# A change to a kernel

A Trainium2 kernel in Tile for eight cores. Each change is traced through the code before it is run; then its result is given, and at the end why.

## The inputs

From the reference program:

~~~python
D_MODEL = 1024
BATCH = 1
SEQ = 512
DEPTH = 2
HEAD_DIM = 64
ROPE_THETA = 10000.0
EPS = 1e-6
Q_BLOCK = 128
A_HEADS = 4
MOBA_BLOCK = 256
MOBA_TOPK = 3
B_HEADS = 8
B_KV_HEADS = 2
WINDOW = 128
C_HEADS = 4
C_HALF = HEAD_DIM // 2
N_BRANCH = 3
D_FF = 2816
CONV_W = 3
A_W = A_HEADS * HEAD_DIM
B_QW = B_HEADS * HEAD_DIM
B_KVW = B_KV_HEADS * HEAD_DIM
C_W = C_HEADS * HEAD_DIM
IN_SIZES = (A_W, A_W, A_W, B_QW, B_KVW, B_KVW, C_W, C_W, C_W, N_BRANCH * D_MODEL)
IN_COLS = sum(IN_SIZES)
SPLIT_POINTS = tuple(np.cumsum(IN_SIZES)[:-1].tolist())
kernel_name = "hybrid_moba_swa_diff_convglu"
_drawn_inputs = setup_float32
def setup_float32(seed: int = 0) -> dict:
    key = jax.random.key(0)
    ks = jax.random.split(key, 24)
    n = jax.random.normal
    f32 = jnp.float32
    def gain(k, shape):
        return 1.0 + 0.02 * n(k, shape, f32)
    return {
        "x": n(ks[0], (BATCH, SEQ, D_MODEL), f32),
        "attn_norm": gain(ks[1], (DEPTH, D_MODEL)),
        "w_in": n(ks[2], (DEPTH, D_MODEL, IN_COLS), f32) * D_MODEL ** -0.5,
        "qn_a": gain(ks[3], (DEPTH, HEAD_DIM)),
        "kn_a": gain(ks[4], (DEPTH, HEAD_DIM)),
        "qn_b": gain(ks[5], (DEPTH, HEAD_DIM)),
        "kn_b": gain(ks[6], (DEPTH, HEAD_DIM)),
        "sinks": 0.5 * n(ks[7], (DEPTH, B_HEADS), f32),
        "qn_c": gain(ks[8], (DEPTH, C_HALF)),
        "kn_c": gain(ks[9], (DEPTH, C_HALF)),
        "lam_q1": 0.1 * n(ks[10], (DEPTH, C_HALF), f32),
        "lam_k1": 0.1 * n(ks[11], (DEPTH, C_HALF), f32),
        "lam_q2": 0.1 * n(ks[12], (DEPTH, C_HALF), f32),
        "lam_k2": 0.1 * n(ks[13], (DEPTH, C_HALF), f32),
        "subln": gain(ks[14], (DEPTH, HEAD_DIM)),
        "w_pa": n(ks[15], (DEPTH, A_W, D_MODEL), f32) * A_W ** -0.5,
        "w_pb": n(ks[16], (DEPTH, B_QW, D_MODEL), f32) * B_QW ** -0.5,
        "w_pc": n(ks[17], (DEPTH, C_W, D_MODEL), f32) * C_W ** -0.5,
        "w_out": n(ks[18], (DEPTH, D_MODEL, D_MODEL), f32) * D_MODEL ** -0.5,
        "mlp_norm": gain(ks[19], (DEPTH, D_MODEL)),
        "w_up": n(ks[20], (DEPTH, D_MODEL, 2 * D_FF), f32) * D_MODEL ** -0.5,
        "conv_w": 0.5 * n(ks[21], (DEPTH, CONV_W, 2 * D_FF), f32),
        "conv_b": 0.01 * n(ks[22], (DEPTH, 2 * D_FF), f32),
        "w_down": n(ks[23], (DEPTH, D_FF, D_MODEL), f32) * D_FF ** -0.5,
    }
def setup_float32(seed=0):
    import zlib
    import numpy as np
    out = dict(_drawn_inputs(seed))
    spreads = {}
    factors = {'qn_a': 8.0,
     'kn_a': 8.0,
     'qn_b': 8.0,
     'kn_b': 8.0,
     'sinks': 200.0,
     'qn_c': 5.146,
     'kn_c': 4.636,
     'subln': 4.746,
     'mlp_norm': 3.711,
     'conv_b': 6.311}
    for name, (base, spread) in spreads.items():
        noise = np.random.default_rng([zlib.crc32(name.encode()), seed]).standard_normal(out[name].shape)
        drawn = base * np.exp(spread * noise) if base else spread * noise
        out[name] = __import__('jax').numpy.asarray(drawn.astype(out[name].dtype))
    for name, factor in factors.items():
        out[name] = (out[name] * factor).astype(out[name].dtype)
    return out
def setup_inputs():
    return {k: jnp.asarray(v).astype(jnp.bfloat16) for k, v in setup_float32(0).items()}
~~~

## The kernel

This version passes the check below.

~~~python
import math
import concourse.bass as bass
import numpy as np
from concourse import mybir
ALU = mybir.AluOpType
AF = mybir.ActivationFunctionType
AX = mybir.AxisListType
BF = mybir.dt.bfloat16
F16 = mybir.dt.float16
F32 = mybir.dt.float32
I32 = mybir.dt.int32
D = 1024
S = 512
NL = 2
FF = 2816
FL = FF // 8
HS = S // 2
EPS = 1e-6
NEG = -1e30
CORES = [list(range(8))]
MT = [(0, 128), (128, 128), (256, 96)]
QK = 384
def input_shard_spec():
    c8 = ("core_a", "core_b", "hbm")
    return {
        "x": (None, None, c8),
        "attn_norm": (None, c8),
        "mlp_norm": (None, c8),
        "w_pa": (None, None, c8),
        "w_pb": (None, None, c8),
        "w_pc": (None, None, c8),
        "w_out": (None, None, c8),
        "w_down": (None, c8, None),
    }
def _rope_table():
    out = np.zeros((S, 144), np.float32)
    pos = np.arange(S, dtype=np.float32)[:, None]
    for dim, o in ((64, 0), (32, 96)):
        h = dim // 2
        inv = (1.0 / (np.float32(10000.0) ** (np.arange(0, dim, 2, dtype=np.float32) / np.float32(dim)))).astype(np.float32)
        ang = (pos * inv[None, :]).astype(np.float32)
        out[:, o:o + h] = np.cos(ang)
        out[:, o + h:o + 2 * h] = -np.sin(ang)
        out[:, o + 2 * h:o + 3 * h] = np.sin(ang)
    return out
def _core_tables():
    sel = np.zeros((8, 128, 64), np.float16)
    mask = np.zeros((8, 128, 256), np.float32)
    for r in range(8):
        p = r % 2
        for j in range(64):
            sel[r, 64 * p + j, j] = 1.0
        q = np.array([c * 128 + 64 * p + j for c in range(2) for j in range(64)])
        mask[r] = np.where(np.arange(256)[None, :] <= q[:, None], 0.0, NEG)
    return sel, mask
def _band_mask():
    j = np.arange(128)[:, None]
    k = np.arange(128)[None, :]
    prev = np.where(k > j, 0.0, NEG)
    own = np.where(k <= j, 0.0, NEG)
    return np.concatenate([prev, own], axis=1).astype(np.float32)
def kernel(tc, ins, outs):
    nc = tc.nc
    out = outs[0]
    V, A, T, G = nc.vector, nc.scalar, nc.tensor, nc.gpsimd
    rope_d = nc.inline_tensor(_rope_table(), name="rope_tab")
    sel_np, mask_np = _core_tables()
    sel_d = nc.inline_tensor(sel_np, name="sel_tab")
    cmask_d = nc.inline_tensor(mask_np, name="cmask_tab")
    bmask_d = nc.inline_tensor(_band_mask(), name="bmask_tab")
    id_d = nc.inline_tensor(np.eye(128, dtype=np.float32), name="id_tab")
    with (
        tc.sbuf_pool(name="const", bufs=1) as cp,
        tc.sbuf_pool(name="wts", bufs=1) as wp,
        tc.sbuf_pool(name="slots", bufs=1) as sp,
        tc.sbuf_pool(name="heads", bufs=2) as dp2,
        tc.sbuf_pool(name="work", bufs=2) as kp,
        tc.psum_pool(name="psmm", bufs=2) as pmm,
        tc.psum_pool(name="psu", bufs=3) as psu,
        tc.psum_pool(name="psa", bufs=2) as psa,
        tc.psum_pool(name="pso", bufs=1) as pso,
    ):
        xin = cp.tile([128, 4, 128], BF, name="xin")
        nc.sync.dma_start(out=xin[:], in_=ins["x"][0].rearrange("(c p) d -> p c d", p=128))
        id32 = cp.tile([128, 128], F32, name="id32")
        nc.scalar.dma_start(out=id32[:], in_=id_d[:, :])
        grow = cp.tile([4, 128], BF, name="grow")
        nc.scalar.dma_start(out=grow[0:2, :], in_=ins["attn_norm"][:, :])
        nc.scalar.dma_start(out=grow[2:4, :], in_=ins["mlp_norm"][:, :])
        ropeb = cp.tile([128, 4, 144], F32, name="ropeb")
        nc.gpsimd.dma_start(out=ropeb[:], in_=rope_d[:, :].rearrange("(c p) e -> p c e", p=128))
        bmask = cp.tile([128, 256], F32, name="bmask")
        nc.gpsimd.dma_start(out=bmask[:], in_=bmask_d[:, :])
        pid = nc.sync.partition_id()
        half = nc.sync.snap(pid // 2)
        quad = nc.sync.snap(pid // 4)
        prow = cp.tile([1, NL, 577], BF, name="prow")
        def load_params(eng, lst):
            for nm, o, n in lst:
                eng.dma_start(out=prow[:, :, o:o + n], in_=ins[nm][:, :].unsqueeze(0))
        load_params(nc.scalar, (("qn_b", 0, 64), ("qn_a", 64, 64), ("kn_b", 128, 64), ("kn_a", 192, 64),
                                ("qn_c", 256, 32), ("kn_c", 320, 32)))
        W = [{}, {}]
        pend = []
        def w3(l):
            return ins["w_in"][l].rearrange("(k p) c -> p k c", p=128)
        def piece(l, key, dst, src, first):
            pend.append((l, key, dst, src, first))
        def feed(hold, n=1):
            for _ in range(min(n, len(pend))):
                l, key, dst, src, first = pend.pop(0)
                if hold is not None:
                    V.tensor_copy(first, hold)
                nc.sync.dma_start(out=dst, in_=src)
        def flush(l, key, hold):
            while any(p[0] == l and p[1] == key for p in pend):
                feed(hold)
        def load_qkv(l):
            wi = w3(l)
            W[l]["qkv"] = wq = wp.tile([128, 8, 576], BF, name="wq")
            B0, C0 = 768, 1536
            for dst, off in ((0, pid * 64 + B0), (64, half * 64), (128, quad * 64 + (B0 + 512)), (192, half * 64 + 256),
                             (256, half * 64 + C0), (320, half * 64 + (C0 + 256)), (384, quad * 64 + (B0 + 640)),
                             (448, half * 64 + 512), (512, half * 64 + (C0 + 512))):
                piece(l, "qkv", wq[:, :, dst:dst + 64], wi[:, :, bass.ds(off, 64)], wq[0:1, 0, dst:dst + 1])
        def load_gates(l):
            W[l]["g"] = wg = wp.tile([128, 8, 3, 128], BF, name="wg")
            for b in range(3):
                for k in range(0, 8, 4):
                    piece(l, "g", wg[:, k:k + 4, b, :], w3(l)[:, k:k + 4, bass.ds(pid * 128 + (2304 + b * 1024), 128)], wg[0:1, k, b, 0:1])
        def load_proj(l):
            W[l]["p"] = wpj = wp.tile([128, 8, 128], BF, name="wpj")
            piece(l, "p", wpj[0:64, :, :], ins["w_pb"][l].rearrange("(h p) c -> p h c", p=64), wpj[0:1, 0, 0:1])
            piece(l, "p", wpj[64:128, 0:4, :], ins["w_pa"][l].rearrange("(h p) c -> p h c", p=64), wpj[64:65, 0, 0:1])
            piece(l, "p", wpj[64:128, 4:8, :], ins["w_pc"][l].rearrange("(h p) c -> p h c", p=64), wpj[64:65, 4, 0:1])
        def load_out(l):
            W[l]["o"] = wo = wp.tile([128, 8, 128], BF, name="wo")
            wi = ins["w_out"][l].rearrange("(k p) c -> p k c", p=128)
            for k in range(0, 8, 4):
                piece(l, "o", wo[:, k:k + 4, :], wi[:, k:k + 4, :], wo[0:1, k, 0:1])
        def load_mlp(l):
            W[l]["u"] = wu = wp.tile([128, 8, 704], BF, name="wu")
            wui = ins["w_up"][l].rearrange("(k p) c -> p k c", p=128)
            for g in range(2):
                for k in range(0, 8, 4):
                    piece(l, "u", wu[:, k:k + 4, g * FL:(g + 1) * FL], wui[:, k:k + 4, bass.ds(pid * FL + g * FF, FL)], wu[0:1, k, g * FL:g * FL + 1])
            W[l]["d"] = wd = wp.tile([128, 3, 1024], BF, name="wd")
            for m in range(3):
                o, n = MT[m]
                piece(l, "d", wd[0:n, m, :], ins["w_down"][l, o:o + n, :], wd[0:1, m, 0:1])
        load_qkv(0)
        feed(None, 9)
        for o in (288, 352):
            V.tensor_copy(prow[:, :, o:o + 32], prow[:, :, o - 32:o])
        for l in range(NL):
            W[l]["cw"] = cw = cp.tile([4, 704], BF, name=f"cw{l}")
        sel = cp.tile([128, 64], F16, name="sel")
        amask = cp.tile([128, 512], F32, name="amask")
        def late_loads():
            load_params(nc.sync, (("lam_q1", 384, 32), ("lam_q2", 416, 32), ("lam_k1", 448, 32), ("lam_k2", 480, 32), ("subln", 512, 64)))
            nc.sync.dma_start(out=prow[:, :, 576:577], in_=ins["sinks"][:, bass.ds(pid, 1)].unsqueeze(0), allow_slow_non_contiguous=True)
            nc.sync.dma_start(out=sel[:], in_=sel_d[bass.ds(pid, 1), :, :].rearrange("o p f -> (o p) f"))
            nc.sync.dma_start(out=amask[:, 256:512], in_=cmask_d[bass.ds(pid, 1), :, :].rearrange("o p f -> (o p) f"))
        def load_cw(l):
            cw = W[l]["cw"]
            for hh in range(2):
                nc.sync.dma_start(out=cw[0:3, hh * FL:(hh + 1) * FL], in_=ins["conv_w"][l, :, bass.ds(pid * FL + hh * FF, FL)])
                nc.sync.dma_start(out=cw[3:4, hh * FL:(hh + 1) * FL], in_=ins["conv_b"][l:l + 1, bass.ds(pid * FL + hh * FF, FL)])
        id16 = cp.tile([128, 128], F16, name="id16")
        V.tensor_copy(id16[:], id32[:])
        idb = cp.tile([128, 128], BF, name="idb")
        V.tensor_copy(idb[:], id32[:])
        onesb = cp.tile([128, 128], BF, name="onesb")
        V.memset(onesb[:], 1.0)
        cq = cp.tile([128, 8], F32, name="cq")
        V.memset(cq[:, 0:4], 1.0 / 64)
        V.memset(cq[:, 4:8], 1.0 / 32)
        mhalf = cp.tile([128, 2], F32, name="mhalf")
        V.memset(mhalf[:], -0.5)
        gps = pmm.tile([128, 512], F32, name="mm")
        T.matmul(gps[:, 0:4], grow[0:4, :], idb[0:4, 0:4], start=True, stop=True)
        gn = cp.tile([128, 4], F32, name="gn")
        V.tensor_copy(gn[:], gps[:, 0:4])
        COS, SIN, SUB, NSINK, SINK, NLAM = [], [], [], [], [], []
        def prep_params(l, engs):
            gb = cp.tile([128, QK], F32, name="gb")
            pb = pmm.tile([128, 512], F32, name="mm")
            T.matmul(pb[:, 0:384], onesb[0:1, :], prow[:, l, 0:384], start=True, stop=True)
            V.tensor_scalar(gb[:, 0:128], pb[:, 0:128], 0.125, None, ALU.mult)
            V.tensor_copy(gb[:, 128:256], pb[:, 128:256])
            V.tensor_scalar(gb[:, 256:320], pb[:, 256:320], 32.0 ** -0.5, None, ALU.mult)
            V.tensor_copy(gb[:, 320:384], pb[:, 320:384])
            cos = cp.tile([128, 4, QK], F32, name="cos")
            sin = cp.tile([128, 4, QK], F32, name="sin")
            g64 = gb[:, 0:256].rearrange("p (g h e) -> p g h e", h=2, e=32)
            g32 = gb[:, 256:384].rearrange("p (g h e) -> p g h e", h=2, e=16)
            COS.append(cos)
            SIN.append(sin)
            for c in range(4):
                yield
                E = engs[c]
                co = cos[:, c, 0:256].rearrange("p (g e) -> p g e", e=32)
                E.tensor_tensor(co, gb[:, 0:256].rearrange("p (g e) -> p g e", e=32),
                                ropeb[:, c, 0:32].unsqueeze(1).to_broadcast([128, 8, 32]), ALU.mult)
                co = cos[:, c, 256:384].rearrange("p (g e) -> p g e", e=16)
                E.tensor_tensor(co, gb[:, 256:384].rearrange("p (g e) -> p g e", e=16),
                                ropeb[:, c, 96:112].unsqueeze(1).to_broadcast([128, 8, 16]), ALU.mult)
                s64 = sin[:, c, 0:256].rearrange("p (g h e) -> p g h e", h=2, e=32)
                s32 = sin[:, c, 256:384].rearrange("p (g h e) -> p g h e", h=2, e=16)
                for h in range(2):
                    E.tensor_tensor(s64[:, :, h, :], g64[:, :, 1 - h, :],
                                    ropeb[:, c, 32 + 32 * h:64 + 32 * h].unsqueeze(1).to_broadcast([128, 4, 32]), ALU.mult)
                    E.tensor_tensor(s32[:, :, h, :], g32[:, :, 1 - h, :],
                                    ropeb[:, c, 112 + 16 * h:128 + 16 * h].unsqueeze(1).to_broadcast([128, 4, 16]), ALU.mult)
        def prep_rest(l):
            pb = pmm.tile([128, 512], F32, name="mm")
            T.matmul(pb[:, 0:128], onesb[0:1, :], prow[:, l, 384:512], start=True, stop=True)
            lamr = cp.tile([128, 128], F32, name="lamr")
            V.tensor_copy(lamr[:], pb[:, 0:128])
            T.matmul(pb[:, 128:193], onesb[0:1, :], prow[:, l, 512:577], start=True, stop=True)
            li = 0.8 - 0.6 * math.exp(-0.3 * l)
            sub = cp.tile([128, 64], F32, name="sub")
            V.tensor_scalar(sub[:], pb[:, 128:192], 1.0 - li, None, ALU.mult)
            sink = cp.tile([128, 2], F32, name="sink")
            V.tensor_copy(sink[:, 0:1], pb[:, 192:193])
            V.tensor_scalar(sink[:, 1:2], pb[:, 192:193], -1.0, None, ALU.mult)
            lp = cp.tile([128, 64], F32, name="lp")
            V.tensor_tensor(lp[:], lamr[:, 0:64], lamr[:, 64:128], ALU.mult)
            ls = cp.tile([128, 4], F32, name="ls")
            V.tensor_reduce(ls[:, 0:2], lp[:].rearrange("p (a b) -> p a b", b=32), AX.X, ALU.add)
            A.activation(ls[:, 2:4], ls[:, 0:2], AF.Exp)
            nlam = cp.tile([128, 1], F32, name="nlam")
            V.tensor_scalar(nlam[:], ls[:, 3:4], ls[:, 2:3], -li, ALU.subtract, ALU.add)
            SUB.append(sub)
            SINK.append(sink)
            NLAM.append(nlam)
        CWT, DIAG = [], []
        def prep_conv(l):
            cps = pmm.tile([128, 512], F32, name="mm")
            cwt = dp2.tile([128, 6, 4], F32, name="cwt")
            dg = dp2.tile([128, 6, 3, 128], F16, name="dg")
            for m in range(6):
                o, n = MT[m % 3]
                o += FL * (m // 3)
                T.matmul(cps[0:n, m * 4:m * 4 + 4], W[l]["cw"][0:4, o:o + n], idb[0:4, 0:4], start=True, stop=True)
            for g in range(2):
                A.activation(cwt[:, 3 * g:3 * g + 2, :], cps[:, 12 * g:12 * g + 8].rearrange("p (m j) -> p m j", j=4), AF.Copy)
                A.activation(cwt[0:96, 3 * g + 2, :], cps[0:96, 12 * g + 8:12 * g + 12], AF.Copy)
            CWT.append(cwt)
            DIAG.append(dg)
            for m in (0, 3, 1, 4, 2, 5):
                yield
                n = MT[m % 3][1]
                for j in range(3):
                    V.tensor_scalar(dg[0:n, m, j, :], id16[0:n, :], cwt[0:n, m, j:j + 1], None, ALU.mult)
        def rsqrt(y, v, n, tag, iters=2):
            V.tensor_scalar(y.bitcast(I32), v.bitcast(I32), -0.5, 1597463007.0, ALU.mult, ALU.add)
            t = kp.tile([128, 16], F32, name=f"nt_{tag}")
            for _ in range(iters):
                V.tensor_tensor(t[:, 0:n], y, y, ALU.mult)
                V.scalar_tensor_tensor(t[:, 0:n], t[:, 0:n], -0.5, v, ALU.mult, ALU.mult)
                V.scalar_tensor_tensor(y, t[:, 0:n], 1.5, y, ALU.add, ALU.mult)
        slots = {}
        shared = []
        for l in range(NL):
            for hf in range(2):
                for nm, shp, dt in (("x1", [128, 8, HS], F16), ("s1", [128, 8, 2], F32), ("y", [128, 8, HS], F16),
                                    ("m", [128, 8, HS], F16), ("x2", [128, 8, HS], F16), ("s2", [128, 8, 2], F32),
                                    ("r", [128, 8, HS], F16)):
                    if l == 0:
                        t = sp.tile(shp, dt, name=f"{nm}_{hf}")
                        shared.append(t[:])
                    else:
                        t = slots[nm, 0, hf]
                    slots[nm, l, hf] = t
        for hf in range(2):
            t = sp.tile([128, 2, 1024], BF, name=f"of_{hf}")
            slots["of", 0, hf] = t
            shared.append(t[:])
        xres = []
        xps = psa.tile([128, 4, 128], BF, name="a")
        for c in range(4):
            T.transpose(xps[:, c, :], xin[:, c, :], idb[:])
        for hf in range(2):
            t = cp.tile([128, HS], F32, name=f"xa{hf}")
            V.tensor_copy(t[:], xps[:, 2 * hf:2 * hf + 2, :].rearrange("p c d -> p (c d)"))
            xres.append(t)
        with tc.collective(replica_groups=CORES, shared_outs=shared, sems=30) as cc:
            sem_it = iter(cc.sems)
            def gather(key, src, ns=2500, **pat):
                dst = slots[key]
                sem = next(sem_it)
                if not pat:
                    pat = {"repeat": "R p f -> S p R f"}
                inc = cc.remote_dma_broadcast_einops(dst[:], src, remote_sem=sem, **pat)
                if ns is None:
                    return lambda t: cc.wait_inc(sem, inc, acquire=[dst[:]])
                cc.wait_inc(sem, inc, acquire=[dst[:]])
                return dst
            def norm_send(l, which, hf, xr):
                gi = l + (0 if which == 1 else 2)
                xg = kp.tile([128, HS], F16, name="xg")
                V.tensor_scalar(xg[:], xr[:], gn[:, gi:gi + 1], None, ALU.mult)
                gather((f"x{which}", l, hf), xg[:])
                sq = kp.tile([128, HS], BF, name="sqx")
                A.activation(sq[:], xr[:], AF.Square)
                return sq, xg
            def sum_send(l, which, hf, sq):
                ps = pmm.tile([128, 512], F32, name="mm")
                for c in range(2):
                    T.matmul(ps[:, c:c + 1], sq[:, c * 128:(c + 1) * 128], onesb[:, 0:1], start=True, stop=True)
                st = kp.tile([128, 2], F32, name="stx")
                V.tensor_copy(st[:], ps[:, 0:2])
                gather((f"s{which}", l, hf), st[:])
            def row_scale(l, which, hf):
                s = slots[f"s{which}", l, hf]
                v = kp.tile([128, 2], F32, name=f"rv{which}")
                V.tensor_reduce(v[:], s[:].rearrange("p r c -> p c r"), AX.X, ALU.add)
                V.tensor_scalar(v[:], v[:], 1.0 / D, EPS, ALU.mult, ALU.add)
                r = kp.tile([128, 2], F32, name=f"rr{which}")
                G.tensor_tensor(r[:], v[:], mhalf[:], ALU.pow)
                return v, r
            def row_bcast(which, hf, r):
                if which == 1:
                    ps = psa.tile([128, 512], F32, name="a")
                else:
                    ps = psu.tile([128, 512], F32, name="u")
                for c in range(2):
                    T.matmul(ps[:, c * 128:(c + 1) * 128], r[:, c:c + 1].to_broadcast([128, 128]), id32[:], start=True, stop=True)
                rb = cp.tile([128, HS], F32, name=f"rb{which}{hf}")
                A.activation(rb[:], ps[:, 0:HS], AF.Copy)
                return rb
            first = [norm_send(0, 1, hf, xres[hf]) for hf in range(2)]
            for hf in range(2):
                sum_send(0, 1, hf, first[hf][0])
            V.memset(amask[:, 0:256], 0.0)
            nat = []
            for c in range(4):
                n_ = cp.tile([128, 768], F16, name=f"nat{c}")
                V.memset(n_[:], 0.0)
                nat.append(n_)
            RR2 = {}
            QT, QS, V16, RB, TH, XB, U16, RR = {}, {}, {}, {}, {}, {}, {}, {}
            clock = [0.0]
            busy = [False]
            def qkv(l, hf):
                w = W[l]
                if hf == 0:
                    QT[l] = dp2.tile([128, 4, 384], F16, name="qt")
                    QS[l] = dp2.tile([128, 3, 4, 64], F16, name="qs")
                    V16[l] = dp2.tile([128, 4, 192], F16, name="v16")
                qt, qs, v16 = QT[l], QS[l], V16[l]
                xs = slots["x1", l, hf]
                qks, a1s, a2s = [], [], []
                st = kp.tile([128, 2, 8], F32, name="stq")
                def rope(ci):
                    c = hf * 2 + ci
                    qk = qks[ci]
                    sq = kp.tile([128, QK], F32, name="sqq")
                    A.activation(sq[:], qk[:, 0:QK], AF.Square)
                    a1 = kp.tile([128, QK], F32, name="a1")
                    V.tensor_tensor(a1[:], qk[:, 0:QK], COS[l][:, c, :], ALU.mult)
                    a2 = kp.tile([128, QK], F32, name="a2")
                    for o, e in ((0, 32), (256, 16)):
                        n = 8 * e
                        src = qk[:, o:o + n].rearrange("p (g h e) -> p g h e", h=2, e=e)
                        dst = a2[:, o:o + n].rearrange("p (g h e) -> p g h e", h=2, e=e)
                        sn = SIN[l][:, c, o:o + n].rearrange("p (g h e) -> p g h e", h=2, e=e)
                        for h in range(2):
                            V.tensor_tensor(dst[:, :, h, :], src[:, :, 1 - h, :], sn[:, :, h, :], ALU.mult)
                    G.tensor_tensor(a1[:], a1[:], a2[:], ALU.add)
                    a1s.append(a1)
                    V.tensor_reduce(st[:, ci, 0:4], sq[:, 0:256].rearrange("p (g e) -> p g e", e=64), AX.X, ALU.add)
                    V.tensor_reduce(st[:, ci, 4:8], sq[:, 256:384].rearrange("p (g e) -> p g e", e=32), AX.X, ALU.add)
                for ci in range(2):
                    cs = slice(ci * 128, (ci + 1) * 128)
                    qk = pmm.tile([128, 512], F32, name="mm")
                    for k in range(8):
                        T.matmul(qk[:, 0:QK], xs[:, k, cs], w["qkv"][:, k, 0:QK], start=k == 0, stop=k == 7)
                    qks.append(qk)
                    yield 1.5, 0.00, 0
                    rope(ci)
                    yield 0.0, 0.00, 0
                t_rope = clock[0] + 2.2
                v, r = row_scale(l, 1, hf)
                vp = pmm.tile([128, 512], F32, name="mm")
                for ci in range(2):
                    cs = slice(ci * 128, (ci + 1) * 128)
                    for k in range(8):
                        T.matmul(vp[:, ci * 192:(ci + 1) * 192], xs[:, k, cs], w["qkv"][:, k, QK:576], start=k == 0, stop=k == 7)
                yield 1.9, 0.00, 0
                for ci in range(2):
                    A.activation(v16[:, hf * 2 + ci, :], vp[:, ci * 192:(ci + 1) * 192], AF.Copy, scale=r[:, ci:ci + 1])
                yield 0.0, max(0.0, t_rope - clock[0]), 0
                ev = kp.tile([128, 2], F32, name="ev")
                V.tensor_scalar(ev[:], v[:], EPS, None, ALU.mult)
                V.tensor_tensor(st[:], st[:], cq[:].unsqueeze(1).to_broadcast([128, 2, 8]), ALU.mult)
                V.tensor_tensor(st[:], st[:], ev[:].unsqueeze(2).to_broadcast([128, 2, 8]), ALU.add)
                rq2 = kp.tile([128, 2, 8], F32, name="rq")
                rsqrt(rq2[:].rearrange("p a b -> p (a b)"), st[:].rearrange("p a b -> p (a b)"), 16, "q")
                yield 0.0, 2.60, 0
                for ci in range(2):
                    c = hf * 2 + ci
                    a1, rq, nt = a1s[ci], rq2[:, ci, :], nat[c]
                    V.tensor_tensor(nt[:, 0:384].rearrange("p (g e) -> p g e", e=192)[:, :, 0:64],
                                    a1[:, 0:128].rearrange("p (g e) -> p g e", e=64),
                                    rq[:, 0:2].unsqueeze(2).to_broadcast([128, 2, 64]), ALU.mult)
                    V.tensor_tensor(nt[:, 512:640].rearrange("p (g e) -> p g e", e=64),
                                    a1[:, 128:256].rearrange("p (g e) -> p g e", e=64),
                                    rq[:, 2:4].unsqueeze(2).to_broadcast([128, 2, 64]), ALU.mult)
                    V.tensor_tensor(nt[:, 256:576].rearrange("p (g e) -> p g e", e=160)[:, :, 0:32],
                                    a1[:, 256:320].rearrange("p (g e) -> p g e", e=32),
                                    rq[:, 4:6].unsqueeze(2).to_broadcast([128, 2, 32]), ALU.mult)
                    V.tensor_tensor(nt[:, 640:704].rearrange("p (g e) -> p g e", e=32),
                                    a1[:, 320:384].rearrange("p (g e) -> p g e", e=32),
                                    rq[:, 6:8].unsqueeze(2).to_broadcast([128, 2, 32]), ALU.mult)
                    yield 0.0, 1.17, 0
                    tk = psa.tile([128, 512], F32, name="a")
                    for g, o in enumerate((0, 512, 640)):
                        T.matmul(tk[:, 128 * g:128 * g + 128], nt[:, o:o + 128], id16[:], start=True, stop=True)
                    tq = psa.tile([128, 512], F32, name="a")
                    for g in range(3):
                        T.matmul(tq[:, 64 * g:64 + 64 * g], nt[:, 128 + 128 * g:256 + 128 * g], sel[:], start=True, stop=True)
                    A.activation(qt[:, c, :], tk[:, 0:384], AF.Copy)
                    A.activation(qs[:, :, c, :], tq[:, 0:192].rearrange("p (g e) -> p g e", e=64), AF.Copy)
                    yield 0.6, 0.2 + 0.6 * ci, 0
                RR[l, hf] = r
            def attn(l, hf):
                while busy[0]:
                    yield 0.0, 0.39, 0
                busy[0] = True
                qt, qs, v16 = QT[l], QS[l], V16[l]
                den = kp.tile([128, 8], F32, name="den")
                nm = kp.tile([128, 8], F32, name="nm")
                ytp = pso.tile([128, HS], F32, name="o")
                def softmax(g, lhsT, rhs, n, mk, init):
                    s = psa.tile([128, 512], F32, name="a")
                    T.matmul(s[:, 0:n], lhsT, rhs, start=True, stop=True)
                    sm = kp.tile([128, 512], F32, name="sm")
                    V.tensor_tensor_reduce(sm[:, 0:n], s[:, 0:n], mk, -1.0, init, ALU.add, ALU.min, nm[:, g:g + 1])
                    p = kp.tile([128, 512], F16, name=f"p{g % 3}")
                    A.activation(p[:, 0:n], sm[:, 0:n], AF.Exp, bias=nm[:, g:g + 1], scale=-1.0, accum_out=den[:, g:g + 1])
                    return p
                def diag(g):
                    dg = kp.tile([128, 128], F16, name=f"dgp{g % 3}")
                    V.tensor_scalar(dg[:], id16[:], den[:, g:g + 1], None, ALU.mult)
                    return dg
                def transposed(terms, n, on_act):
                    tp = psa.tile([128, 512], F32, name="a")
                    for b in range(n // 128):
                        for i, (p, dg) in enumerate(terms):
                            T.matmul(tp[:, b * 128:(b + 1) * 128], p[:, b * 128:(b + 1) * 128], dg[:], start=i == 0, stop=i == len(terms) - 1)
                    pT = kp.tile([128, 512], F16, name="pT")
                    if on_act:
                        A.activation(pT[:, 0:n], tp[:, 0:n], AF.Copy)
                    else:
                        V.tensor_copy(pT[:, 0:n], tp[:, 0:n])
                    return pT
                nb = 2 * (hf + 1)
                n = 128 * nb
                mk = amask[:, 512 - n:512]
                qsl = [qs[:, g, 2 * hf:2 * hf + 2, :].rearrange("p c e -> p (c e)") for g in range(3)]
                p0 = softmax(3, qsl[1], qt[:, 0:nb, 256:384], n, mk, 3.0e38)
                p1 = softmax(4, qsl[2], qt[:, 0:nb, 256:384], n, mk, 3.0e38)
                yield 0.4, 0.78, 0
                wp_ = []
                for ci in range(2):
                    c = hf * 2 + ci
                    blks = [c] if c == 0 else [c - 1, c]
                    nn = 128 * len(blks)
                    p = softmax(ci, qt[:, c, 0:128], qt[:, blks[0]:blks[-1] + 1, 128:256], nn, bmask[:, 256 - nn:256], SINK[l][:, 1:2])
                    wp_.append((p, blks, nn))
                    if ci == 0:
                        V.reciprocal(den[:, 3:5], den[:, 3:5])
                        V.tensor_scalar(den[:, 4:5], den[:, 4:5], NLAM[l][:], None, ALU.mult)
                        dgc = [diag(3), diag(4)]
                    yield 0.2, 0.65, 0
                feed(wp_[0][0][0:1, 0:1])
                pT = transposed([(p0, dgc[0]), (p1, dgc[1])], n, False)
                es = kp.tile([128, 2], F32, name="es")
                A.activation(es[:], nm[:, 0:2], AF.Exp, bias=SINK[l][:, 0:1])
                yield 0.8, 0.39, 0
                pA = softmax(2, qsl[0], qt[:, 0:nb, 128:256], n, mk, 3.0e38)
                V.tensor_tensor(den[:, 0:2], den[:, 0:2], es[:], ALU.add)
                V.reciprocal(den[:, 0:2], den[:, 0:2])
                feed(wp_[1][0][0:1, 0:1])
                yield 0.2, 0.52, 0
                o = psa.tile([128, 512], F32, name="a")
                for b in range(nb):
                    T.matmul(o[:, 0:64], pT[:, b * 128:(b + 1) * 128], v16[:, b, 128:192], start=b == 0, stop=b == nb - 1)
                so = kp.tile([128, 64], F32, name="so")
                vv = kp.tile([128, 4], F32, name="vv")
                A.activation(so[:], o[:, 0:64], AF.Square, accum_out=vv[:, 0:1])
                V.tensor_scalar(vv[:, 1:2], vv[:, 0:1], 1.0 / 64, EPS, ALU.mult, ALU.add)
                G.tensor_tensor(vv[:, 2:3], vv[:, 1:2], mhalf[:, 0:1], ALU.pow)
                yield 0.3, 0.39, 0
                for ci in range(2):
                    p, blks, nn = wp_[ci]
                    pT = transposed([(p, diag(ci))], nn, True)
                    yield 0.25, 0.78, 0
                    for b, kc in enumerate(blks):
                        T.matmul(ytp[0:64, ci * 128:(ci + 1) * 128], v16[:, kc, 0:64], pT[:, b * 128:(b + 1) * 128], start=b == 0, stop=b == len(blks) - 1)
                    if ci == 0:
                        V.reciprocal(den[:, 2:3], den[:, 2:3])
                        dga = diag(2)
                        feed(pT[0:1, 0:1])
                    yield 0.2, 0.00, 0
                yc = kp.tile([128, 64], F16, name="yc")
                V.scalar_tensor_tensor(yc[:], o[:, 0:64], vv[:, 2:3], SUB[l][:], ALU.mult, ALU.mult)
                pT = transposed([(pA, dga)], n, False)
                yield 0.5, 0.91, 0
                T.matmul(ytp[64:128, 128:256], yc[:], id16[:], start=True, stop=True)
                for b in range(nb):
                    T.matmul(ytp[64:128, 0:128], v16[:, b, 64:128], pT[:, b * 128:(b + 1) * 128], start=b == 0, stop=b == nb - 1)
                yt = kp.tile([128, HS], F16, name="yt")
                V.tensor_copy(yt[:], ytp[:])
                gather(("y", l, hf), yt[:])
                busy[0] = False
                feed(yc[0:1, 0:1])
                yield 0.4, 0.00, 1
            def gates(l, hf):
                w = W[l]
                RB[l, hf] = row_bcast(1, hf, RR[l, hf])
                yield 0.6, 0.0, 1
                TH[l, hf] = th = cp.tile([128, 3, HS], F16, name=f"th{hf}")
                xs = slots["x1", l, hf]
                for b in range(3):
                    gp = pmm.tile([128, 512], F32, name="mm")
                    for k in range(8):
                        T.matmul(gp[:, 0:HS], w["g"][:, k, b, :], xs[:, k, :], start=k == 0, stop=k == 7)
                    z = kp.tile([128, HS], F32, name="z")
                    V.tensor_tensor(z[:], gp[:, 0:HS], RB[l, hf][:], ALU.mult)
                    A.activation(th[:, b, :], z[:], AF.Tanh, scale=0.5)
                    feed(th[0:1, b, 0:1])
                    yield 1.05, 0.0, 1
            def proj(l, hf):
                w, th = W[l], TH[l, hf]
                ys = slots["y", l, hf]
                pB = pmm.tile([128, 512], F32, name="mm")
                pAC = pmm.tile([128, 512], F32, name="mm")
                for R in range(8):
                    T.matmul(pB[:, 0:HS], w["p"][0:64, R, :], ys[0:64, R, :], start=R == 0, stop=R == 7)
                for g in range(2):
                    dst = pAC[:, g * HS:(g + 1) * HS].rearrange("p (c q j) -> p c q j", c=2, q=2)
                    for q in range(2):
                        for i in range(4):
                            T.matmul(dst[:, :, q, :], w["p"][64:128, 4 * g + i, :], ys[64:128, 2 * i + q, g * 128:(g + 1) * 128],
                                     start=i == 0, stop=i == 3)
                m1 = kp.tile([128, HS], F16, name="m1")
                V.scalar_tensor_tensor(m1[:], th[:, 1, :], 1.0, pB[:, 0:HS], ALU.add, ALU.mult)
                m2 = kp.tile([128, HS], F16, name="m2")
                V.scalar_tensor_tensor(m2[:], th[:, 0, :], 1.0, pAC[:, 0:HS], ALU.add, ALU.mult)
                V.tensor_tensor(m1[:], m1[:], m2[:], ALU.add)
                m3 = kp.tile([128, HS], F16, name="m3")
                V.scalar_tensor_tensor(m3[:], th[:, 2, :], 1.0, pAC[:, HS:S], ALU.add, ALU.mult)
                mg = kp.tile([128, HS], F16, name="mg")
                V.tensor_tensor(mg[:], m1[:], m3[:], ALU.add)
                gather(("m", l, hf), mg[:])
            def outp(l, hf):
                w = W[l]
                ms = slots["m", l, hf]
                po = pmm.tile([128, 512], F32, name="mm")
                for k in range(8):
                    T.matmul(po[:, 0:HS], w["o"][:, k, :], ms[:, k, :], start=k == 0, stop=k == 7)
                XB[l, hf] = xr2 = cp.tile([128, HS], F32, name=f"xb{hf}")
                V.scalar_tensor_tensor(xr2[:], po[:, 0:HS], 0.5, xres[hf][:], ALU.mult, ALU.add)
                return norm_send(l, 2, hf, xr2)
            ST = {}
            def mlp_up(l, hf):
                w = W[l]
                xs = slots["x2", l, hf]
                r = RR2[l, hf]
                U16[l, hf] = u16 = cp.tile([128, 6, HS + 2], F16, name=f"u16{hf}")
                if hf == 0:
                    V.memset(u16[:, :, 0:2], 0.0)
                else:
                    for a in range(0, 6, 3):
                        V.tensor_copy(u16[:, a:a + 2, 0:2], U16[l, 0][:, a:a + 2, HS:HS + 2])
                        V.tensor_copy(u16[0:96, a + 2, 0:2], U16[l, 0][0:96, a + 2, HS:HS + 2])
                at = kp.tile([128, 3, HS], F16, name="at")
                sg = cp.tile([128, 3, HS], F32, name="sg")
                ST[l, hf] = u16, at, sg
                rbs = []
                ups = {}
                def up_(p):
                    o, n = MT[p]
                    up = psu.tile([128, 2, HS], F32, name="u")
                    for g in range(2):
                        for k in range(8):
                            T.matmul(up[0:n, g, :], w["u"][:, k, o + g * FL:o + g * FL + n], xs[:, k, :], start=k == 0, stop=k == 7)
                        yield 1.0, 0.0, 2
                    if not rbs:
                        rbs.append(row_bcast(2, hf, r))
                    rb = rbs[0]
                    V.tensor_tensor(u16[0:n, p:p + 4:3, 2:2 + HS], up[0:n], rb[0:n, :].unsqueeze(1).to_broadcast([n, 2, HS]), ALU.mult)
                    feed(u16[0:1, p, 2:3], 2)
                def conv_(p):
                    o, n = MT[p]
                    cv = psu.tile([128, 2, HS], F32, name="u")
                    for g in range(2):
                        for j in range(3):
                            T.matmul(cv[0:n, g, :], DIAG[l][0:n, p + 3 * g, j, 0:n], u16[0:n, p + 3 * g, j:j + HS], start=j == 0, stop=j == 2)
                    A.activation(sg[0:n, p, :], cv[0:n, 0, :], AF.Silu, bias=CWT[l][0:n, p, 3:4])
                    V.scalar_tensor_tensor(at[0:n, p, :], cv[0:n, 1, :], CWT[l][0:n, p + 3, 3:4], sg[0:n, p, :], ALU.add, ALU.mult)
                for p in range(3):
                    yield from up_(p)
                    if p:
                        conv_(p - 1)
                        yield 0.7, 0.0, 2
            def mlp_down(l, hf):
                w = W[l]
                u16, at, sg = ST[l, hf]
                n = MT[2][1]
                cv = psu.tile([128, 2, HS], F32, name="u")
                for g in range(2):
                    for j in range(3):
                        T.matmul(cv[0:n, g, :], DIAG[l][0:n, 2 + 3 * g, j, 0:n], u16[0:n, 2 + 3 * g, j:j + HS], start=j == 0, stop=j == 2)
                A.activation(sg[0:n, 2, :], cv[0:n, 0, :], AF.Silu, bias=CWT[l][0:n, 2, 3:4])
                V.scalar_tensor_tensor(at[0:n, 2, :], cv[0:n, 1, :], CWT[l][0:n, 5, 3:4], sg[0:n, 2, :], ALU.add, ALU.mult)
                yield 0.7, 1.0, 2
                pt = cp.tile([128, 8, HS], F16, name="pt")
                for j2 in range(4):
                    dp = psu.tile([128, 2, HS], F32, name="u")
                    for g in range(2):
                        j = 2 * j2 + g
                        for m in range(3):
                            n = MT[m][1]
                            T.matmul(dp[:, g, :], w["d"][0:n, m, j * 128:(j + 1) * 128], at[0:n, m, :], start=m == 0, stop=m == 2)
                    A.activation(pt[:, 2 * j2:2 * j2 + 2, :], dp[:], AF.Copy)
                    feed(pt[0:1, 2 * j2, 0:1])
                    yield 0.85, 0.0, 2
                gather(("r", l, hf), pt[:], rearrange="R p S f -> S p R f")
            def total(l, hf):
                rs = slots["r", l, hf]
                pr = pmm.tile([128, 512], F32, name="mm")
                for k in range(8):
                    T.matmul(pr[:, 0:HS], id16[:], rs[:, k, :], start=k == 0, stop=k == 7)
                if l + 1 < NL:
                    xr3 = cp.tile([128, HS], F32, name=f"xa{hf}")
                    V.tensor_tensor(xr3[:], pr[:, 0:HS], XB[l, hf][:], ALU.add)
                    xres[hf] = xr3
                    sq, _ = norm_send(l + 1, 1, hf, xr3)
                    yield 0.9, 1.3, 0
                    sum_send(l + 1, 1, hf, sq)
                    yield 0.1, 3.4, 0
                else:
                    xo = kp.tile([128, HS], BF, name="xo")
                    V.tensor_tensor(xo[:], pr[:, 0:HS], XB[l, hf][:], ALU.add)
                    yield 0.9, 0.4, 0
                    tp = psa.tile([128, 2, 128], BF, name="a")
                    for b in range(2):
                        T.transpose(tp[:, b, :], xo[:, b * 128:(b + 1) * 128], idb[:])
                    on = kp.tile([128, 2, 128], BF, name="on")
                    V.tensor_copy(on[:], tp[:])
                    of = gather(("of", 0, hf), on[:], repeat="R p c d -> S p c (R d)")
                    nc.sync.dma_start(out=out[0, hf * HS:(hf + 1) * HS, :].rearrange("(c p) d -> p c d", p=128), in_=of[:])
                    yield 0.2, 0.0, 0
            def weave(main, side):
                side = iter(side)
                for y in main:
                    yield y
                    next(side, None)
                for _ in side:
                    pass
            def stream(hf):
                for l in range(NL):
                    nxt = l + 1 < NL and hf == 1
                    if l == 1:
                        flush(l, "qkv", xres[hf][0:1, 0:1])
                    yield from qkv(l, hf)
                    if nxt:
                        load_qkv(1)
                    if l == 0 and hf == 0:
                        prep_rest(0)
                    yield from attn(l, hf)
                    t_y = clock[0] + 4.7
                    flush(l, "g", QT[l][0:1, 0, 0:1])
                    yield from weave(gates(l, hf), prep_conv(0) if l == 0 and hf == 0 else ())
                    if nxt:
                        load_gates(1)
                    yield 0.0, max(0.0, t_y - clock[0]), 0
                    flush(l, "p", QT[l][0:1, 0, 0:1])
                    proj(l, hf)
                    if nxt:
                        load_proj(1)
                    yield 1.8, 6.0, 0
                    flush(l, "o", QT[l][0:1, 0, 0:1])
                    sq, _ = outp(l, hf)
                    if nxt:
                        load_out(1)
                    yield 0.9, 1.3, 0
                    sum_send(l, 2, hf, sq)
                    yield 0.1, 2.9, 0
                    RR2[l, hf] = row_scale(l, 2, hf)[1]
                    yield 0.0, 0.0, 2
                    flush(l, "u", QT[l][0:1, 0, 0:1])
                    flush(l, "d", QT[l][0:1, 0, 0:1])
                    if l == 0 and hf == 0:
                        prep_rest(1)
                        side = prep_params(1, (V, V, V, V))
                    else:
                        side = prep_conv(1) if l == 0 else ()
                    yield from weave(mlp_up(l, hf), side)
                    yield from mlp_down(l, hf)
                    if nxt:
                        load_mlp(1)
                    yield 0.0, 4.5, 0
                    yield from total(l, hf)
            for _ in prep_params(0, (V, V, G, G)):
                pass
            load_gates(0)
            load_proj(0)
            load_out(0)
            load_mlp(0)
            late_loads()
            load_cw(0)
            load_cw(1)
            feed(first[1][1][0:1, 0:1], 11)
            with tc.manual_schedule(engines={mybir.EngineType.PE}):
                live = [[0.0, 0, hf, stream(hf)] for hf in range(2)]
                while live:
                    ready = [e for e in live if e[0] <= clock[0] + 0.05]
                    e = min(ready, key=lambda e: (e[1], e[2])) if ready else min(live, key=lambda e: (e[0], e[2]))
                    clock[0] = max(clock[0], e[0])
                    try:
                        pe, lat, cls = next(e[3])
                    except StopIteration:
                        live.remove(e)
                        continue
                    clock[0] += pe
                    e[0], e[1] = clock[0] + lat, cls
~~~

## The check

Each version is built for the chip and then run in the instruction-level simulator with its race detector on. The run must end, and the outputs must be finite and agree with the reference within bounds. A version can fail by a data race, a semaphore race, a deadlock, NaN or inf, wrong values, a read of memory that it has not written, or a refusal by the build. The simulator fills memory that was never written with NaN and refuses most reads of bytes that still belong to an earlier tile. Tile gives a tile its slot at its first write; tiles of one tag take their slots in the order in which the code first writes them, while other ready work may be reordered; a deadlock over slots is found when the kernel is built.

## Change 1, to the kernel above

~~~diff
--- before.py
+++ after.py
@@ -716,7 +716,7 @@
             load_cw(0)
             load_cw(1)
             feed(first[1][1][0:1, 0:1], 11)
-            with tc.manual_schedule(engines={mybir.EngineType.PE}):
+            with tc.manual_schedule(engines={mybir.EngineType.PE, mybir.EngineType.DVE}):
                 live = [[0.0, 0, hf, stream(hf)] for hf in range(2)]
                 while live:
                     ready = [e for e in live if e[0] <= clock[0] + 0.05]
~~~

### Trace

1. The diff has one hunk. `tc.manual_schedule(engines={mybir.EngineType.PE})` becomes a set of PE and DVE. No shape, address, semaphore, bank or tag changes. What changes is which engines keep the written order inside the block: every `V.` instruction emitted from the two `stream(hf)` generators is now pinned as the matmuls already were. ACT and Pool work stays free to move.

2. Legality. `mybir.EngineType.DVE` names the VectorE under the same enum as PE. No operand moves to another engine, and the `clock` arithmetic does not read the engine set. The emission order is therefore the same as before, and no space sum is needed.

3. Data order. Can pinning add a race? It only removes freedom on one queue. Dependencies and semaphores still come from tile accesses, so no pair of accesses loses its order.

4. Slots. A pinned engine cannot step over an instruction that waits for a slot. The question is whether some tag has more live tiles, in written order, than its `bufs`, with the freeing read on DVE behind the waiting write. `kp` is `tc.sbuf_pool(name="work", bufs=2)`, and both streams share its tags. The longest-held tag there is `a1`: each `rope(ci)` does `a1 = kp.tile([128, QK], F32, name="a1")`, and `a1s.append(a1)` keeps it until `a1, rq, nt = a1s[ci], ...`. One `qkv` call therefore holds two tiles, the whole tag.

5. Running the driver by hand from clock 0. Both entries are ready, and `min` by (class, hf) picks stream 0.
- Stream 0 emits ci=0 matmuls, `yield 1.5, 0.00, 0`: clock 1.5, entry 1.5. It is still ready and wins on hf.
- `rope(0)` writes a1 number 1; zero yield; ci=1 matmuls; clock 3.0; `rope(1)` writes a1 number 2; zero yield.
- `t_rope = 3.0 + 2.2 = 5.2`. `row_scale`, the `vp` matmuls, `yield 1.9`: clock 4.9.
- The `v16` copies, then `yield 0.0, max(0.0, t_rope - clock[0])`, which is 0.3: entry 5.2. The ready limit is 4.95, so only stream 1 (entry 0) is ready.

6. Stream 1 emits its ci=0 matmuls: clock 6.4, entry 6.4. Stream 0 (5.2) is ready and wins. It emits `ev`, the `st` operations and `rsqrt`, then `yield 0.0, 2.60, 0`: entry 9.0. Stream 1 is now the only ready one and emits `rope(0)`, whose `V.tensor_tensor(a1[:], qk[:, 0:QK], COS[l][:, c, :], ALU.mult)` is the first write of a1 number 3.

7. Who frees a slot for number 3? Number 1 is last read by stream 0's `V.tensor_tensor(nt[:, 640:704]...)` for ci=0, and number 2 by its ci=1 twin. Both are emitted only after stream 0 (entry 9.0) resumes, so they follow number 3's first write in written order, on DVE. With DVE pinned, the write waits for a release that needs those later DVE reads, and those reads sit behind the write. The cycle is closed on one engine.

8. Could another engine break it? `G.tensor_tensor(a1[:], a1[:], a2[:], ALU.add)` also touches number 1, but that is not its last access. The remaining readers are all `V.` calls. Before the change DVE was free: the scheduler could pass the stalled write and run the `nt` multiplies, which need only `rq2` and a1 numbers 1 and 2, so the tag drained.

9. Other shared tags, briefly. `stq`, `rq`, `ev`, `den` and `nm` are one per call, so two streams fit in two slots. `sub`, `sink` and `nlam` have one slot: `prep_rest(1)` comes roughly 17 units after stream 0's attention ends, while `attn(0,1)` takes about 10, so their old readers precede. `o` in `attn` holds one of two `psa` slots while the other cycles; nothing closes there.

10. Weighing. The forecast takes it that the listed engines keep written order, as the block's careful PE interleave implies. Under that reading the a1 cycle arises in the first layer on every schedule, before any data fault could matter, and should be found while the kernel is built: a deadlock over slots.

Verdict before the run: it deadlocks (chance of passing: 6 in 100).

### Result

The version deadlocked.

~~~text
concourse.bass_interp.DeadlockException: Deadlock detected!
Tile a1_408 (needed by I-409, InstTensorTensor from kernel.py::362) is waiting for a slot of tag 'a1' (without tag= or offset=, a tile's tag is its name) of pool 'work' (bufs=2); all of that tag's slots are held by a1_328, a1_349.
Tile mm_444 (needed by I-445, InstMatmult from kernel.py::390) is waiting for a slot of tag 'mm' (without tag= or offset=, a tile's tag is its name) of pool 'psmm' (bufs=2); all of that tag's slots are held by mm_384, mm_418.
If the tiles on a line above must be live at the same time, raise bufs= for their tag or give some of them another tag.
Core 0, ins I-411, InstTensorTensor from kernel.py::370 deadlocked waiting for instruction I-409, InstTensorTensor from kernel.py::362 to start in instruction I-411
Core 0, ins I-412, InstTensorTensor from kernel.py::370 deadlocked waiting for instruction I-409, InstTensorTensor from kernel.py::362 to start in instruction I-412
Core 0, ins I-412, InstTensorTensor from kernel.py::370 deadlocked waiting for instruction I-411, InstTensorTensor from kernel.py::370 to start in instruction I-412
Core 0, ins I-413, InstTensorTensor from kernel.py::370 deadlocked waiting for instruction I-411, InstTensorTensor from kernel.py::370 to start in instruction I-413
Core 0, ins I-414, InstTensorTensor from kernel.py::370 deadlocke
~~~

## Trying a fix

Steps 5 to 7 found this fault. `a1_328` and `a1_349` are stream 0's two tiles, and `a1_408`, needed by I-409, is stream 1's first. `mm_384` and `mm_418` are stream 1's score tiles behind that write. A repair must supply four `a1` slots, two for each half.

~~~diff
--- before.py
+++ after.py
@@ -359,5 +359,5 @@
                     sq = kp.tile([128, QK], F32, name="sqq")
                     A.activation(sq[:], qk[:, 0:QK], AF.Square)
-                    a1 = kp.tile([128, QK], F32, name="a1")
+                    a1 = kp.tile([128, QK], F32, name=f"a1{hf}")
                     V.tensor_tensor(a1[:], qk[:, 0:QK], COS[l][:, c, :], ALU.mult)
                     a2 = kp.tile([128, QK], F32, name="a2")
~~~

Each half then has its own two slots, and its next layer writes them after the old reads. The clock order shows no other tag over its `bufs` with a release behind pinned DVE work; both `proj` calls that could meet a held `mm` tile fall while the other half is past `qkv`. The new tag adds 3072 bytes per partition to roughly 206500, under about 212990. A miscount of space or of the emission order is the remaining risk. Chance of passing: 87 in 100.

The patched version passed the check.

The run confirms that four `a1` slots keep DVE in written order without deadlock; the patched version was not run on a chip. It cures the fault and gives up 3072 bytes per partition, while keeping the whole change. The pass shows that the tiles fit, not the forecast's total. The paragraph before the patch calls `mm_384` and `mm_418` "stream 1's score tiles" behind that write: they are `qk` projection tiles, and I-409 itself reads `mm_384`, whose matmuls are written before it. That paragraph also says that a repair must supply four `a1` slots: that holds only while the written interleave stays as it is, and an emission order that puts stream 0's `nt` multiplies before stream 1's first `a1` write would also open this cycle.

## Why change 1 failed

The rule comes from the message together with the code. A tag's slots pass on in the order of first writes, and the listed DVE keeps its written order, so a DVE write waiting for a slot blocks the later DVE reads that would free it. The same `a1` lines and interleave stand in the passing kernel, where the free DVE order protected them.

On a chip. The build stops while the instructions are being ordered, so no program exists and nothing reaches a chip.

The trace in hindsight. Two side remarks were off. Step 4 calls `a1` the longest-held tag of the `work` pool, but `rr1` is held longer, written in `row_scale` during `qkv` and read last by `row_bcast` in `gates`, after the whole attention; it takes one tile per `qkv` call. Step 9 puts `prep_rest(1)` roughly 17 units after stream 0's attention and gives `attn(0,1)` about 10; by the driver they are about 19 and 13, and the old readers still precede. The verdict turns on neither. Steps 5 to 7 decided it, and their driver run (4.9, 5.2, 6.4, 9.0) recounts correctly. Step 10 rested on the reading that a listed engine keeps written order through a slot wait, and the deadlock bears that out. Step 9 named no second fault, and the patched version, with DVE still listed, met none.

To carry over. When an engine is added to `manual_schedule`, run the written interleave of the streams and check, for each shared tag, that at each first write at least one of its `bufs` slots is free or can be released without any work that comes after that write on a listed engine, or that depends on such work through another engine.
